# A change to a kernel

A Trainium2 kernel in raw Bass. Each change is traced through the code before it is run; then its result is given, and at the end why.

## The inputs

From the reference program:

~~~python
D_MODEL = 1024
BATCH = 1
SEQ = 512
DEPTH = 1
HEAD_DIM = 64
FOX_HEADS = 8
SB_HEADS = 4
POOL_GROUPS = 4
POOL_WINDOWS = (2, 4, 8, 16)
POOL_GROUP_DIM = 64
FOX_W = FOX_HEADS * HEAD_DIM
SB_W = SB_HEADS * HEAD_DIM
POOL_W = POOL_GROUPS * POOL_GROUP_DIM
D_MIX = FOX_W + POOL_W + SB_W
Q_BLOCK = 128
EPS = 1e-6
NEG = -1e30
IN_SPLITS = (
    FOX_W, FOX_W, FOX_W, FOX_W,
    FOX_HEADS,
    POOL_W, POOL_W,
    SB_W, SB_W, SB_W, SB_W,
)
D_IN = sum(IN_SPLITS)
DEPTH_2 = 2
N_A_LAYERS = DEPTH_2 // 2
N_B_LAYERS = DEPTH_2 - N_A_LAYERS
M_HEADS = 4
M_DV = D_MODEL // M_HEADS
M_DK = M_DV // 2
M_CHUNK = 64
GATE_CAP = 15.0
M_QK_W = M_HEADS * M_DK
M_V_W = M_HEADS * M_DV
M_IN_COLS = 2 * M_QK_W + 2 * M_V_W + 2 * M_HEADS
M_SPLITS = [M_QK_W, 2 * M_QK_W, 2 * M_QK_W + M_V_W, 2 * M_QK_W + 2 * M_V_W, 2 * M_QK_W + 2 * M_V_W + M_HEADS]
A_HEAD_DIM = 64
A_Q_HEADS = D_MODEL // A_HEAD_DIM
A_KV_HEADS = 4
A_GROUP = A_Q_HEADS // A_KV_HEADS
WINDOW = 128
PLE_DIM = 256
def setup_inputs(seed=0):
    out = dict(first_inputs(seed))
    for name, value in second_inputs(seed + 1).items():
        if name != "x":
            out[name + "_2"] = value
    return out
def setup_inputs(seed=0):
    import zlib
    import numpy as np
    out = dict(_drawn_inputs(seed))
    spreads = {}
    factors = {'norm_g': 4.388,
     'q_norm_g': 31.036,
     'k_norm_g': 26.308,
     'pool_scale': 22.882,
     'a_b_igate_2': 200.0,
     'a_head_norm_g_2': 200.0,
     'kv_b_2': 8.0,
     'b_b_q_2': 47.857,
     'b_sinks_2': 8.0,
     'b_b_o_2': 4.247,
     'ple_b_gate_2': 8.0,
     'a_b_fgate_2': 8.0}
    for name, (base, spread) in spreads.items():
        noise = np.random.default_rng([zlib.crc32(name.encode()), seed]).standard_normal(out[name].shape)
        drawn = base * np.exp(spread * noise) if base else spread * noise
        out[name] = __import__('jax').numpy.asarray(drawn.astype(out[name].dtype))
    for name, factor in factors.items():
        out[name] = (out[name] * factor).astype(out[name].dtype)
    return out
~~~

## The kernel

This version passes the check below. Parts that the changes do not touch are left out, as marked.

~~~python
from contextlib import ExitStack
import numpy as np
import concourse.bass as bass
from concourse import mybir
F32 = mybir.dt.float32
F32R = mybir.dt.float32r
I32 = mybir.dt.int32
BF16 = mybir.dt.bfloat16
ACT = mybir.ActivationFunctionType
ALU = mybir.AluOpType
P = 128
T = 512
NT = T // P
D = 1024
KD = D // P
D_FF = 4 * D
HALF_FF = D_FF // 2 // P
HD = 64
# ... lines 19 to 22 left out
PAD = POOL_WINDOWS[-1]
ROPE_DIM, ROPE_THETA = 16, 500000.0
ROPE_APART = 32
ALPHA = float((2 * 2) ** 0.25)
EPS, LN_EPS, CAP = 1e-6, 1e-5, 15.0
QK_SCALE = HD ** -0.5
NEG = -1e30
RAW_SLOTS, W_SLOTS = 2, 4
# ... lines 31 to 36 stand in the diff
PACKED_AT = {0: 0, 1: T, 3: T + 3 * P, 2: 2 * T}
PACKED = 2 * T + 2 * P
OUT1_ORDER = (0, 1, 2, 3, 6, 7, 4, 5)
_MLP = [("proj{0}a", 4, 0.25, "act"), ("up{0}a", 16, 1, "act"), ("down{0}a", 8, 2, "dve"), ("up{0}b", 16, 1, "act"),
        ("down{0}b", 8, 2, "dve"), ("proj{0}b", 4, 0.25, "act"), ("gate{0}", 8, 1, "dve")]
PHASES = [("qk1", 8, 1, "dve"), ("sbfg1", 11, 1, "act"), ("v1", 4, 1, "act"),
          ("late1", 6, 1, "act"), ("out1", 8, 1, "dve"),
# ... lines 44 to 50 stand in the diff
        self.first, self.tiles, self.per_tile, self.reader = first, tiles, per_tile, reader
        self.blocks = int(tiles * per_tile)
        self.last = first + self.blocks
        self.act_before, self.dve_before = act_before, dve_before
        self.before = act_before if reader == "act" else dve_before
        self.bank_read = {}
def plan():
    out, block, act, dve, held = {}, 0, 0, 0, {}
    for name, tiles, per_tile, reader in PHASES:
# ... lines 60 to 66 stand in the diff
        dve += tiles * (reader == "dve")
    return out, block
PLAN, N_BLOCKS = plan()
def constant_columns():
# ... lines 71 to 81 left out
    count = np.minimum(np.arange(PAD)[None, None, :] + 1.0, window[:, :, None])
# ... lines 83 to 103 left out
PARAM_WIDTHS = [("norm_g", 8), ("b_f", 1), ("q_norm_g", 1), ("k_norm_g", 1), ("pool_scale", 2), ("b_gates", 2),
                ("head_g", 8), ("b_rope", 10), ("sinks", Q_HEADS), ("b_o", 8),
                ("mix_g0", 8), ("mix_b0", 8), ("mlp_g0", 8), ("mlp_b0", 8), ("ple_b0", 8),
                ("mix_g1", 8), ("mix_b1", 8), ("mlp_g1", 8), ("mlp_b1", 8), ("ple_b1", 8), ("w_pool", 2 * P), ("b_v", 2 * P)]
PARAM_AT = {}
for _name, _width in PARAM_WIDTHS:
# ... lines 110 to 115 stand in the diff
        step(i, i)
    if full > 2:
        with eng.Fori(1, full) as g:
            for j in range(group):
                step(g * group + j, j)
    elif full == 2:
        for j in range(group):
            step(group + j, j)
    if full:
        for j in range(n - full * group):
            step(full * group + j, j)
def early(i, n):
    return isinstance(i, int) and i < n
def build(nc, x, weights, constants, params, positions, ple_in, out):
    with ExitStack() as ctx:
        def sb(name, shape, dt=F32, where=None):
            if where is None:
                return ctx.enter_context(nc.sbuf_tensor(name, shape, dt, side="right"))
            return where.enter_context(nc.sbuf_tensor(name, shape, dt, side="left"))
        def sem(name):
            return ctx.enter_context(nc.semaphore(name))
        X = sb("X", [P, KD, T])
        A_hi = sb("A_hi", [P, KD, T], F32R, ctx)
        A_lo = sb("A_lo", [P, KD, T], F32R, ctx)
        W_raw = sb("W_raw", [P, RAW_SLOTS, KD * P])
        W_hi = sb("W_hi", [P, W_SLOTS, KD * P], F32R, ctx)
        W_lo = sb("W_lo", [P, W_SLOTS, KD * P], F32R, ctx)
        CONST = sb("CONST", [P, CONSTANTS.shape[1]])
        PARAM = sb("PARAM", [P, N_PARAMS])
        SUM, SQSUM = sb("SUM", [P, T]), sb("SQSUM", [P, T])
        SQ = sb("SQ", [P, 2, T])
        MEAN = sb("MEAN", [P, T])
        COS, SIN = sb("COS", [P, T]), sb("SIN", [P, T])
        MIX = sb("MIX", [P, 2, T])
        SMALL = sb("SMALL", [P, 64])
# ... lines 151 to 158 left out
        with ExitStack() as part:
# ... lines 160 to 170 left out
            with ExitStack() as sub:
# ... lines 172 to 175 left out
                PR, PT = sb("PR", [P, 2, T], F32, sub), sb("PT", [P, 4, T], F32, sub)
# ... lines 177 to 186 left out
        with ExitStack() as part:
# ... lines 188 to 193 left out
            DEC = sb("DEC", [P, M_HEADS, PACKED], F32, part)
# ... lines 195 to 203 left out
            QK3 = sb("QK3", [P, 10, T], F32, part)
            V3 = sb("V3", [P, NT, 2, P], F32, part)
            RAWQ = sb("RAWQ", [P, 2, T], F32, part)
# ... lines 207 to 209 left out
            B_hi, B_lo = sb("B_hi", [P, KD, T], F32R, part), sb("B_lo", [P, KD, T], F32R, part)
# ... lines 211 to 220 left out
        PS = ctx.enter_context(nc.psum_tensor("PS", [P, 8, T], F32))
# ... lines 222 to 224 left out
        def param(name, i=0, rows=slice(None)):
            at = PARAM_AT[name][0]
            return PARAM[rows, at + i:at + i + 1]
# ... lines 228 to 232 left out
        w_hi, w_lo = sem("w_hi"), sem("w_lo")
        raw_hi, raw_lo = sem("raw_hi"), sem("raw_lo")
        block_done = sem("block_done")
        sums_read = {"act": sem("sums_read_act"), "dve": sem("sums_read_dve")}
        by_act, by_dve = sums_read["act"], sums_read["dve"]
        a_hi, a_lo = sem("a_hi"), sem("a_lo")
# ... lines 239 to 266 left out
        m_tanh, m_capped, m_soft, m_log_f, m_shifted, m_rows, m_cols_turned, m_cols = (
            sem("m_" + n) for n in ("tanh", "capped", "soft", "log_f", "shifted", "rows", "cols_turned", "cols"))
        m_spread, m_dec, m_scored, m_w, m_weighed, m_var, m_sd, m_normed, m_turned = (
            sem("m_" + n) for n in ("spread", "dec", "scored", "w", "weighed", "var", "sd", "normed", "turned"))
        m_scaled = sem("m_scaled")
        late_gates = sem("late_gates")
# ... lines 273 to 278 stand in the diff
                self.pairs, self.keys, self.column = pairs, keys, column
                self.scored = sem(name + "_scored")
# ... lines 281 to 287 left out
                self.read_by_dve = sem(name + "_read_by_dve")
# ... lines 289 to 292 left out
                self.shared = sem(name + "_shared")
                self.steps = per_pair * pairs
# ... lines 295 to 297 left out
            return 0, (i + 1) * P
        def swa_keys(i):
# ... lines 300 to 307 stand in the diff
        def fox_width(g):
            return sum(width for at, i, width in fox_blocks(g))
        FOX = Attention("fox", 4, 3, fox_keys, lambda i, h: 2 * i + h)
        SWA = Attention("swa", 8, NT, swa_keys, lambda i, h: NT * h + i)
# ... lines 312 to 328 left out
        def packed(buffer, slot, j=None, skip=0, width=None):
# ... lines 330 to 347 left out
        class Own:
# ... lines 349 to 354 left out
            def wait(self):
                n = self.n
                if self.loop is not None:
                    n = self.start + (self.n - self.start) + self.loop * self.per
                self.eng.wait_ge(self.s, n)
# ... lines 360 to 365 left out
        A_STAGE = {n: i for i, n in enumerate(["norm", "mixed1", "x1", "mixed2", "ln0", "ln1", "ple0", "mixed3",
# ... lines 367 to 369 left out
        def _(sp):
            sp.dma_start(W_raw[:, 0, :], weights[0]).then_inc(w_in[0], 16)
            sp.dma_start(PARAM[:, 0:KD], params[:, 0:KD]).then_inc(g_in, 16)
            for part in range(X_PARTS):
                tiles = slice(part * KD // X_PARTS, (part + 1) * KD // X_PARTS)
                sp.dma_start(X[:, tiles, :], x[:, tiles, :]).then_inc(x_in[part], 16)
            sp.dma_start(W_raw[:, 1, :], weights[1]).then_inc(w_in[1], 16)
            sp.dma_start(CONST[:, 0:FIRST_CONSTANTS], constants[:, 0:FIRST_CONSTANTS]).then_inc(c_in, 16)
            sp.dma_start(PARAM[:, KD:], params[:, KD:]).then_inc(p_in, 16)
            def fetch(n, s):
                if early(n, RAW_SLOTS):
# ... lines 381 to 387 stand in the diff
            sp.wait_ge(half_embedded, 1)
            sp.dma_start(out[KD - 1][:, HALVES[0]], X[:, KD - 1, HALVES[0]]).then_inc(out_done, 16)
            sp.wait_ge(by_dve, PLAN["gate1"].before + KD)
            sp.dma_start(out[KD - 1][:, HALVES[1]], X[:, KD - 1, HALVES[1]]).then_inc(out_done, 16)
            sp.wait_ge(out_done, 16 * (KD + 1))
        @block.gpsimd
        def _(pool):
            def split(n, s, use):
                r = s % RAW_SLOTS
                pool.wait_ge(w_in[r], 16 * (use + 1))
                if not early(n, W_SLOTS):
                    pool.wait_ge(block_done, n - W_SLOTS + 1)
                pool.tensor_tensor(HOLD[:, 1 + s:2 + s], HOLD[:, 0:1], HOLD[:, 0:1], ALU.add)
                pool.tensor_scalar(W_hi[:, s, :], W_raw[:, r, :], 1.0, 1.0, ALU.mult, ALU.mult).then_inc(w_hi, 1)
                pool.wait_ge(w_hi, n + 1)
                pool.tensor_tensor(W_lo[:, s, :], W_raw[:, r, :], W_hi[:, s, :].bitcast(F32),
                                   ALU.subtract).then_inc(w_lo, 1)
# ... lines 405 to 409 left out
            with pool.Fori(1, N_BLOCKS // W_SLOTS) as g:
                for s in range(W_SLOTS):
                    split(g * W_SLOTS + s, s, g * uses + s // RAW_SLOTS)
            for n in range(N_BLOCKS // W_SLOTS * W_SLOTS, N_BLOCKS):
                split(n, n % W_SLOTS, n // RAW_SLOTS)
# ... lines 415 to 421 stand in the diff
                    if i in ph.bank_read:
                        reader, count = ph.bank_read[i]
                        pe.wait_ge(sums_read[reader], count)
                def low_products(k):
                    if k == 0 and apart:
                        pe.wait_ge(x1_lo, 1)
                    else:
                        pe.wait_ge(a_lo, ready_at + k + (0 if apart else 1))
                    moving = X1_lo[:] if k == 0 and apart else lo[:, k, :]
                    for i in range(WOVEN):
                        slot = (ph.first + i) % W_SLOTS
                        done = pe.matmul(PS[:, i, :], W_hi[:, slot, k * P:k * P + P], moving, start=False,
                                         stop=k == KD - 1)
                        if k == KD - 1:
                            done.then_inc(block_done, 1)
# ... lines 437 to 459 left out
                def tile_by_halves(j):
# ... lines 461 to 463 left out
                    for half, bank in zip(HALVES, HALF_BANKS):
                        for k in range(KD):
# ... lines 466 to 468 left out
                            done = pe.matmul(PS[:, bank, half], W_hi[:, slot, w], lo[:, k, half], start=False,
                                             stop=k == KD - 1)
                        done.then_inc(half_gated if half is HALVES[0] else block_done, 1)
                def tile(i, j):
# ... lines 473 to 484 left out
                    else:
                        pe.wait_ge(sums_read[ph.reader], ph.before + i - ACC + 1)
                    for b in range(per):
                        slot = (ph.first + j * per + b) % W_SLOTS
                        pe.wait_ge(w_lo, i * per + (ph.first + b + 1))
# ... lines 490 to 495 stand in the diff
                            first, last = at == 0, at == per * KD - 1
                            pe.matmul(PS[:, bank, :], W_hi[:, slot, w], hi[:, kk, :], start=first, stop=False)
                            pe.matmul(PS[:, bank, :], W_lo[:, slot, w], hi[:, kk, :], start=False, stop=False)
                            done = pe.matmul(PS[:, bank, :], W_hi[:, slot, w], lo[:, kk, :], start=False, stop=last)
                        done.then_inc(block_done, 1)
# ... lines 501 to 507 left out
            def value_product(phase, finished):
                ph, banks = PLAN[phase], VALUE_BANKS[phase]
                def multiply(b, t, k):
                    slot, tokens = (ph.first + b) % W_SLOTS, slice(t * P, t * P + P)
                    w = slice(k % 2 * T, k % 2 * T + T)
                    if k == 0 and banks[t] in ph.bank_read:
                        reader, count = ph.bank_read[banks[t]]
# ... lines 515 to 519 left out
                for b in range(ph.tiles - 1):
                    pe.wait_ge(w_lo, ph.first + b + 1)
                    for k in (2 * b, 2 * b + 1):
                        for t in range(NT):
                            done = multiply(b, t, k)
# ... lines 525 to 527 left out
                for t in range(NT):
                    for k in (2 * b, 2 * b + 1):
                        done = multiply(b, t, k)
                    done.then_inc(block_done if t == NT - 1 else finished, 1)
            def window_values(between):
                ph, banks = PLAN["v3"], VALUE_BANKS["v3"]
                def multiply(b, t, k):
# ... lines 535 to 537 left out
                    first, last = k == 0 and t % 2 == 0, k == KD - 1
# ... lines 539 to 572 left out
            def raw_product():
# ... lines 574 to 608 left out
                for i in range(1, ph.tiles):
# ... lines 610 to 613 left out
                    for k in range(KD):
# ... lines 615 to 618 left out
                        done = pe.matmul(PS[:, bank, :], W_lo[:, slot, w], R_hi[:, k, :], start=False, stop=k == KD - 1)
                        if i == 3 and k == 3:
                            spread_rstd(0)
                    done.then_inc(block_done, 1)
# ... lines 623 to 633 left out
                pe.matmul(bank, HEAD_MEAN_R[:], SQ_hi[:, i % 2, :], start=True, stop=False)
                pe.matmul(bank, HEAD_MEAN_R[:], SQ_lo[:, i % 2, :], start=False, stop=True).then_inc(qk_ms, 1)
# ... lines 636 to 641 stand in the diff
                    mm = pe.transpose(PS[:, share_bank(S, p), i * P:i * P + P], wide[:, i * P:i * P + P], const("ident"))
                mm.then_inc(S.spread, 1)
            def weigh_step(S, p, i, values, moving):
                keys_from, width = S.keys(i)
# ... lines 646 to 651 left out
            def forgetting_attention():
                def scores(g):
                    p = g // 3
                    if g >= 2:
                        pe.wait_ge(FOX.exped, 2 * (g - 1))
                    elif g == 1:
                        pe.wait_ge(by_act, PLAN["v1"].before + 2)
                    for at, i, width in fox_blocks(g):
                        for h in range(2):
                            half = slice(h * HD, h * HD + HD)
                            pe.matmul(PS[:, score_bank(g, h), at:at + width], QK[half, p, i * P:i * P + P],
                                      QK[half, p + 4, 0:width], start=at == 0, stop=False, skip_group_check=True)
                    for at, i, width in fox_blocks(g):
                        for h in range(2):
                            half = slice(h * HD, h * HD + HD)
                            pe.matmul(PS[:, score_bank(g, h), at:at + width], ONE_B[half, :], NEG_C[half, 2 * p + h, 0:width],
                                      start=False, stop=False, skip_group_check=True)
                    for at, i, width in fox_blocks(g):
                        for h in range(2):
                            mm = pe.matmul(PS[:, score_bank(g, h), at + width - P:at + width], IDENT_B[:], FOX_MASK_B[:],
                                           start=False, stop=True, skip_group_check=True)
                    mm.then_inc(FOX.scored, 1)
# ... lines 674 to 710 left out
                spread_inverse(FOX, FOX.pairs - 1)
                late_tile(1, 2, range(2, KD))
            def window_attention():
                def scores(g):
# ... lines 715 to 726 stand in the diff
                    for i in (2 * c, 2 * c + 1):
                        first, width = swa_keys(i)
                        for h in range(2):
                            half = slice(h * HD, h * HD + HD)
                            mm = pe.matmul(PS[:, score_bank(g, h), window_columns(i)], QK3[half, p + 2, i * P:i * P + P],
                                           QK3[half, p // 4, first:first + width], start=False, stop=True,
                                           skip_group_check=True)
                    mm.then_inc(SWA.scored, 1)
                def copied(v):
                    pe.wait_ge(SWA.read_by_dve if v % 2 else SWA.read_by_act, v // 2 + 1)
                def transposes(v):
# ... lines 738 to 740 left out
                    else:
                        pe.wait_ge(by_dve, PLAN["v3"].before + v + 1)
# ... lines 743 to 745 left out
                def weigh(v):
                    p, i = v // NT, v % NT
                    copied(v)
                    if i == 0 and p:
                        pe.wait_ge(mix_ready, 3 * KD + p)
# ... lines 751 to 770 stand in the diff
            def pool_product(c):
                pe.wait_ge(pooled, c + 1)
                at = PARAM_AT["w_pool"][0] + c * P
                pe.matmul(PS[:, 7 - c, :], PARAM[:, at:at + P], POOLED[:, c, :], start=True, stop=True).then_inc(pool_done, 1)
            def late_tile(i, bank, tiles=range(KD)):
                ph = PLAN["late1"]
                slot = (ph.first + i) % W_SLOTS
                pe.wait_ge(w_lo, ph.first + i + 1)
                for k in tiles:
# ... lines 780 to 782 left out
                    done = pe.matmul(PS[:, bank, :], W_hi[:, slot, w], A_lo[:, k, :], start=False, stop=k == KD - 1)
                if tiles[-1] == KD - 1:
                    done.then_inc(block_done, 1)
# ... lines 786 to 790 left out
            def stick_breaking():
                def scores(c):
                    if c == 0:
                        pe.wait_ge(mix_ready, KD + FOX_HEADS // 2)
                    for j in range(NT):
                        if c == 0 and j == 2:
                            pe.wait_ge(by_act, late + 2)
                        for h in (2 * c, 2 * c + 1):
                            half = slice(h % 2 * HD, h % 2 * HD + HD)
                            mm = pe.matmul(packed_scores(h, j), SBK[half, c, j * P:j * P + P], SBQ[half, c, j * P:T],
                                           start=j != 3, stop=True, skip_group_check=True)
                    for j in range(NT):
                        for h in (2 * c, 2 * c + 1):
                            mm = pe.matmul(packed_scores(h, j)[:, 0:P], IDENT_B[:], BEFORE_B[:], start=False, stop=True,
                                           skip_group_check=True)
                    mm.then_inc(sb_scored, 1)
                def sums(h):
                    def add(part, j):
# ... lines 809 to 879 left out
                def scores(h):
                    if h >= 2:
                        pe.wait_ge(m_w, h)
                    for j in (1, 3, 2, 0):
                        if h == 0 and j == 0:
                            pe.wait_ge(by_act, PLAN["out2"].act_before)
                        mm = pe.matmul(memory_scores(h, j), MQK[:, 2 * h + 1, j * P:j * P + P], MQK[:, 2 * h, j * P:T],
                                       start=j != 3, stop=True, skip_group_check=True)
                    mm.then_inc(m_scored, 1)
# ... lines 889 to 919 left out
            def layer_stats(n):
# ... lines 921 to 931 left out
                spread_columns(MEAN_AT, 4).then_inc(mean_ready, 1)
                project(l, half, 2, 1)
# ... lines 934 to 942 stand in the diff
                ph = PLAN[f"proj{l}" + half]
                slot, bank = ph.first % W_SLOTS, PROJECTION_BANKS[i]
                if k == 0:
                    if i == 0:
                        pe.wait_ge(p_lo, l + 1)
                        pe.wait_ge(w_lo, ph.first + 1)
                    if bank in ph.bank_read:
                        reader, count = ph.bank_read[bank]
                        pe.wait_ge(sums_read[reader], count)
# ... lines 952 to 955 left out
                if k == 1:
                    mm.then_inc(block_done if i == ph.tiles - 1 else proj_part, 1)
# ... lines 958 to 985 left out
            pe.wait_ge(by_act, PLAN["o2"].before + KD - 1)
# ... lines 987 to 989 left out
            from_a("out2", "mixed2", woven=True,
                   between=lambda k: [turn_memory(f) for f in between_tiles.get(k, ())])
            layer_stats(0)
            mlp(0)
# ... lines 994 to 1000 stand in the diff
        @block.scalar
        def _(act):
            own = Own(act, act_own)
            held, tables = [0], [8]
            def sums(phase, step):
                ph = PLAN[phase]
                def tile(i, j):
                    act.wait_ge(block_done, (i + 1) * int(ph.per_tile) + ph.first)
                    step(i, PS[:, j % ACC, :], ph.before + i)
                grouped(act, ph.tiles, tile, ACC)
            def split(source, k, stage, ready, at):
                act.wait_ge(ready, at)
                act.activation(A_hi[:, k, :], source, ACT.Copy).then_inc(a_hi, 1)
# ... lines 1014 to 1101 left out
            def widen(S, p):
                order = "p (i h) -> p i h" if S is FOX else "p (h i) -> p i h"
# ... lines 1104 to 1109 left out
            def forgetting_attention():
                def exponent(g, h):
# ... lines 1112 to 1114 left out
                    for first, i, width in fox_blocks(g):
                        at = FOX.column(i, h)
                        last = act.activation(PR[:, h, first:first + width], PS[:, score_bank(g, h), first:first + width],
# ... lines 1118 to 1134 left out
                widen(FOX, FOX.pairs - 1)
            def window_attention():
# ... lines 1137 to 1142 stand in the diff
                    act.wait_ge(SWA.maxed, v // 2 + 1)
                    if v >= 4:
                        act.wait_ge(SWA.turned, v - 3)
                    act.activation(PR3[:, v % 4, h * width:h * width + width], PS[:, score_bank(v // 2, h), window_columns(i)],
                                   ACT.Exp, bias=SMALL[:, at:at + 1],
# ... lines 1148 to 1154 left out
                for g in range(2 * SWA.pairs):
                    p, c = g // 2, g % 2
                    exponent(2 * g, 0)
                    if g >= 2:
                        copy(2 * g - 2)
                    exponent(2 * g, 1)
                    exponent(2 * g + 1, 0)
                    exponent(2 * g + 1, 1)
                    if g == 1:
                        copy(0)
                    if c == 0 and p:
                        widen(SWA, p - 1)
                    if c:
                        act.wait_ge(SWA.sink_in, p + 1)
# ... lines 1169 to 1174 stand in the diff
            def stick_breaking():
                def weights(h):
                    later = slice(PACKED_AT[1], PACKED)
# ... lines 1178 to 1181 left out
                def softplus_pair(c):
# ... lines 1183 to 1185 left out
                    for h in (2 * c, 2 * c + 1):
                        z = packed(ATT, h % 2)
                        own(act.activation(z, packed_scores(h), ACT.Abs))
                        own.wait()
# ... lines 1190 to 1299 left out
            def layer_norm(n, g, b, stage):
# ... lines 1301 to 1313 left out
                for k in range(KD):
# ... lines 1315 to 1318 left out
                    if k == 3:
                        act.activation(X[:, 0, :], X[:, 0, :], ACT.Identity, scale=param(g, 0),
                                       bias=param(b, 0)).then_inc(x_home, 1)
# ... lines 1322 to 1342 left out
            def embed(l):
# ... lines 1344 to 1358 left out
                for i in range(KD - 1):
                    act.wait_ge(block_done, ph.first + i + 1)
# ... lines 1361 to 1363 left out
                act.wait_ge(block_done, ph.last)
                gate(KD - 1, PS[:, HALF_BANKS[1], HALVES[1]], None)
# ... lines 1366 to 1377 stand in the diff
            sums("sbfg1", gates_sb_pool)
            act.wait_ge(by_act, PLAN["v1"].before)
            act.activation(G1[:, 0:4, :], G1[:, 0:4, :], ACT.Silu).then_inc(late_gates, 1)
            def fox_gate_rows():
# ... lines 1382 to 1386 left out
                act.dma_start(SIN[:].bitcast(I32), positions.broadcast_to([P, T])).then_inc(pos_in, 16)
# ... lines 1388 to 1419 left out
            squares("out2", 0, 0)
            layer_norm(0, "mix_g0", "mix_b0", "ln0")
# ... lines 1422 to 1428 stand in the diff
            layer_norm(2, "mix_g1", "mix_b1", "ln2")
            mlp(1)
            embed(1)
        @block.vector
        def _(dve):
            own = Own(dve, dve_own)
            def low_part(k, stage_at, source, count=None):
                dve.wait_ge(a_hi, (k if count is None else count) + (stage_at + 1))
                dve.tensor_tensor(A_lo[:, k, :], source, A_hi[:, k, :].bitcast(F32), ALU.subtract).then_inc(a_lo, 1)
# ... lines 1438 to 1614 left out
            def window_attention():
                stage_at = KD * A_STAGE["mixed3"]
# ... lines 1617 to 1629 left out
                def copy(v):
# ... lines 1631 to 1634 left out
                    dve.tensor_copy(PT3[:, v % 4, 0:width], PS[:, 7, 0:width]).then_inc(SWA.read_by_dve, 1)
                def sinks(p):
                    dve.wait_ge(SWA.maxed, 2 * (p + 1))
                    dve.tensor_tensor(by_head(8), by_head(0), sink_pair(p).unsqueeze(2).broadcast_to([P, 2, NT]),
                                      ALU.add).then_inc(SWA.sink_in, 1)
                def inverse(p):
# ... lines 1641 to 1643 left out
                    own.wait()
                    dve.reciprocal(total, total).then_inc(SWA.inverted, 1)
                def mix(p):
                    dve.wait_ge(SWA.spread, p + 1)
                    dve.tensor_copy(SHARE3[:], PS[:, share_bank(SWA, p), :]).then_inc(SWA.shared, 1)
                    dve.wait_ge(SWA.shared, p + 1)
                    if p:
# ... lines 1651 to 1656 stand in the diff
                window_values(1)
                for g in range(2 * SWA.pairs):
# ... lines 1659 to 1666 left out
                        inverse(p - 1)
                    if c and p:
# ... lines 1669 to 1674 stand in the diff
                mix(SWA.pairs - 1)
                low_part(SWA.pairs - 1, stage_at, MIX[:, 0, :])
            def pool(c):
                if c == 0:
                    dve.wait_ge(by_act, PLAN["sbfg1"].act_before + 7)
# ... lines 1680 to 1682 left out
                for s in range(steps):
                    rows = slice(HD, P) if s == steps - 1 else slice(0, P)
                    own.wait()
# ... lines 1686 to 1688 left out
                own.wait()
# ... lines 1690 to 1877 left out
            def matrix_memory():
# ... lines 1879 to 1930 left out
                low_part(2, 24, MIX[:, 0, :])
                norm_scales(M_HEADS - 1, 1)
                for f in range(4, KD):
                    mix(f)
                    low_part(f - 1, 24, MIX[:, (f - 1) % 2, :])
# ... lines 1936 to 1953 stand in the diff
                dve.tensor_copy(MINUS_R[:, 0, :], const("minus_later"))
                dve.tensor_copy(MINUS_R[:, 1, :], const("minus_one")).then_inc(minus_in, 1)
# ... lines 1956 to 1993 left out
def _blocks(w):
    k, m = w.shape
    if m % P:
        w = np.concatenate([w, np.zeros((k, P - m % P), w.dtype)], 1)
        m = w.shape[1]
    return w.reshape(k // D, KD, P, m // P, P).transpose(3, 0, 2, 1, 4).reshape(-1, P, D)
def _token_blocks(w):
    k = D // w.shape[1]
    return w.reshape(KD // k, k, P, D // k).transpose(0, 2, 1, 3).reshape(KD // k, P, D)
def _columns(v):
    return np.asarray(v).reshape(-1, P).T
def lay_out(a):
# ... lines 2006 to 2013 left out
    q_cols = np.concatenate([np.arange(h * HD, h * HD + HD) for h in Q_ORDER])
    half, rest = ROPE_DIM // 2, ROPE_DIM + ROPE_APART - ROPE_DIM // 2
    in_head = np.concatenate([np.arange(0, half), np.arange(ROPE_DIM, rest), np.arange(half, ROPE_DIM), np.arange(rest, HD)])
    q_rope = np.concatenate([h * HD + in_head for h in Q_ORDER])
    k_rope = np.concatenate([h * HD + in_head for h in range(256 // HD)])
    stream = [_blocks(w) for w in (fq, fk, ff, sq, sk, px, fg)] + [_token_blocks(fv)]
# ... lines 2020 to 2022 left out
    def mlp(l):
# ... lines 2024 to 2028 left out
        for s in (0, half):
            yield _blocks(up[:, s:s + half])
            yield _blocks(down[s:s + half])
# ... lines 2032 to 2039 stand in the diff
        c[at:at + v.size, 0] = v
        return c
# ... lines 2042 to 2084 left out
~~~

## The check

Each version is built for the chip and then run in the instruction-level simulator with its race detector on. The run must end, and the outputs must be finite and agree with the reference within bounds. A version can fail by a data race, a semaphore race, a deadlock, NaN or inf, wrong values, a read of memory that it has not written, or a refusal by the build. The simulator fills memory that was never written with NaN and refuses most reads of bytes that still belong to an earlier tile.

## Change 1, to the kernel above

~~~diff
--- before.py
+++ after.py
@@ -31,6 +31,9 @@
 X_PARTS = 4
 WOVEN = 3
 ACC = 4
+ROPE_TILES = (0, 2, 3, 4, 5, 1, 6, 7, 8, 9)
+ROPE_FIRST = 4
+ROPED_FOR_PAIR = (2, 3, 4, 5, 7, 8, 9, 10)
 PROJECTION_BANKS = (0, 1, 3, 7)
 VALUE_BANKS = {"v1": (4, 5, 6, 7), "v2a": (1, 2, 3, 0), "v2b": (4, 5, 6, 7), "v3": (6, 7)}
 VALUE_BANKS.update({f"proj{l}{half}": PROJECTION_BANKS for l in range(2) for half in "ab"})
@@ -44,7 +47,7 @@
           ("qk2", 9, 1, "act"), ("v2a", 4, 1, "act"), ("v2b", 4, 1, "act"), ("o2", 8, 1, "act"),
           ("out2", 8, 1, "dve")]
 PHASES += [(n.format(0), t, b, e) for n, t, b, e in _MLP]
-PHASES += [("rope3", 10, 1, "act"), ("v3", 2, 1, "dve"), ("out3", 8, 1, "dve")]
+PHASES += [("rope3", 4, 1, "act"), ("v3", 2, 1, "dve"), ("rope3b", 6, 1, "act"), ("out3", 8, 1, "dve")]
 PHASES += [(n.format(1), t, b, e) for n, t, b, e in _MLP]
 class Phase:
     def __init__(self, first, tiles, per_tile, act_before, dve_before, reader):
@@ -60,7 +63,7 @@
         ph = out[name] = Phase(block, tiles, per_tile, act, dve, reader)
         ph.bank_read = dict(held)
         banks = VALUE_BANKS.get(name, [i % ACC for i in range(tiles)])
-        if name != "late1":
+        if name not in ("late1", "rope3b"):
             held.update({bank: (reader, ph.before + i + 1) for i, bank in enumerate(banks)})
         block += out[name].blocks
         act += tiles * (reader == "act")
@@ -110,6 +113,12 @@
     PARAM_AT[_name] = (sum(w for _, w in PARAM_AT.values()), _width)
 N_PARAMS = sum(w for _, w in PARAM_WIDTHS)
 Q_ORDER = [(2 * g + half) * 4 + j for g in range(2) for j in range(4) for half in range(2)]
+FILL_UNITS = (5, 5, 5, 5, 4, 4, 4, 4, 4, 4, 4)
+OUT3_EARLY = {11: (0, 1), 12: (2, 3), 13: (4,), 15: (5,)}
+def filling(g):
+    first = sum(FILL_UNITS[:g])
+    return [(u // KD, u % KD) for u in range(first, first + FILL_UNITS[g])] if g < len(FILL_UNITS) else []
+FILLED_IN = [next(g for g in range(len(FILL_UNITS)) if (n, KD - 1) in filling(g)) for n in range(len(ROPE_TILES) - ROPE_FIRST)]
 def grouped(eng, n, step, group=4):
     full = n // group
     for i in range(min(n, group)):
@@ -273,6 +282,7 @@
         x1_hi, x1_lo = sem("x1_hi"), sem("x1_lo")
         half_gated, half_embedded = sem("half_gated"), sem("half_embedded")
         HALVES, HALF_BANKS = (slice(0, 2 * P), slice(2 * P, T)), (3, 5)
+        halves_swapped = sem("halves_swapped")
         rope_swapped, roped, window_set = sem("rope_swapped"), sem("roped"), sem("window_set")
         class Attention:
             def __init__(self, name, pairs, per_pair, keys, column):
@@ -300,8 +310,13 @@
             return (0, P) if i == 0 else ((i - 1) * P, 2 * P)
         MEAN_AT, RSTD_AT = 48, 60
         O_BANK, SPREAD_BANK = 1, 0
+        FILL_BANK = 0
         def share_bank(S, p):
-            return 6 if S is SWA and p == SWA.pairs - 1 else SPREAD_BANK
+            if S is FOX:
+                return SPREAD_BANK
+            return 6 if p == SWA.pairs - 1 else 7
+        def raw_rope(n):
+            return (RAWQ[:, 1, :], MIX[:, 1, :])[n % 2]
         FOX_GROUPS = [[(0, 0), (P, 1)], [(0, 2)], [(0, 3)]]
         def fox_blocks(g):
             return [(at, i, (i + 1) * P) for at, i in FOX_GROUPS[g % 3]]
@@ -381,7 +396,29 @@
                     return
                 sp.wait_ge(w_lo, n - RAW_SLOTS + 1)
                 sp.dma_start(W_raw[:, s, :], weights[n]).then_inc(w_in[s], 16)
-            grouped(sp, N_BLOCKS, fetch, RAW_SLOTS)
+            def fetches(first, last):
+                whole, end = -(-first // RAW_SLOTS), last // RAW_SLOTS
+                for n in range(first, min(last, whole * RAW_SLOTS)):
+                    fetch(n, n % RAW_SLOTS)
+                if whole < end:
+                    with sp.Fori(whole, end) as g:
+                        for s in range(RAW_SLOTS):
+                            fetch(g * RAW_SLOTS + s, s)
+                for n in range(max(first, end * RAW_SLOTS), last):
+                    fetch(n, n % RAW_SLOTS)
+            def swap_halves(n):
+                sp.wait_ge(by_act, PLAN["rope3b"].act_before + n + 1)
+                if n >= 2:
+                    sp.wait_ge(roped, ROPE_FIRST + n - 1)
+                for to in range(0, P, ROPE_APART):
+                    rows, swapped = slice(to, to + ROPE_APART), slice(to ^ ROPE_APART, (to ^ ROPE_APART) + ROPE_APART)
+                    sp.dma_start(SQ[rows, n % 2, :], raw_rope(n)[swapped, :]).then_inc(halves_swapped, 16)
+            ahead = PLAN["rope3b"].first + W_SLOTS + RAW_SLOTS
+            fetches(RAW_SLOTS, ahead)
+            for n in range(PLAN["rope3b"].tiles):
+                swap_halves(n)
+                fetch(ahead + n, (ahead + n) % RAW_SLOTS)
+            fetches(ahead + PLAN["rope3b"].tiles, N_BLOCKS)
             for i in range(KD - 1):
                 sp.wait_ge(by_dve, PLAN["gate1"].before + i + 1)
                 sp.dma_start(out[i], X[:, i, :]).then_inc(out_done, 16)
@@ -415,7 +452,7 @@
         @block.tensor
         def _(pe):
             def product(phase, hi, lo, ready, ready_at, beside=None, woven=False,
-                        between=None, by_halves=False, apart=False, order=range(KD)):
+                        between=None, by_halves=False, apart=False, order=range(KD), begun=0):
                 ph = PLAN[phase]
                 per = max(1, int(ph.per_tile))
                 def bank_free(i):
@@ -490,6 +527,8 @@
                         for count, k in enumerate(order):
                             kk = b * KD + k
                             at = b * KD + count
+                            if early(i, 1) and count < begun:
+                                continue
                             if early(i, 1):
                                 pe.wait_ge(ready, ready_at + at + 1)
                             w = slice(k * P, k * P + P)
@@ -636,6 +675,8 @@
             def spread_inverse(S, p):
                 wide = TO_TURN[:] if S is FOX else RAWQ[:, 0, :]
                 pe.wait_ge(S.widened, p + 1)
+                if S is SWA and p < SWA.pairs - 1:
+                    pe.wait_ge(SWA.read_by_dve, 2 * p + 3)
                 if S is FOX and p == 0:
                     pe.wait_ge(by_act, PLAN["late1"].before + 1)
                 for i in range(NT):
@@ -715,12 +756,14 @@
                     p, c = g // 2, g % 2
                     if g == 0:
                         pe.wait_ge(window_set, 1)
-                        pe.wait_ge(roped, 3)
-                        pe.wait_ge(by_act, PLAN["rope3"].before + 8)
+                        pe.wait_ge(roped, ROPED_FOR_PAIR[0])
+                        pe.wait_ge(by_act, PLAN["rope3"].before + ROPE_FIRST)
                     elif g == 1:
-                        pe.wait_ge(roped, 10)
+                        pe.wait_ge(roped, ROPE_FIRST)
                     else:
                         pe.wait_ge(SWA.exped, 4 * (g - 1))
+                        if c == 0 and ROPED_FOR_PAIR[p] > ROPE_FIRST:
+                            pe.wait_ge(roped, ROPED_FOR_PAIR[p])
                     for h in range(2):
                         pe.matmul(PS[:, score_bank(g, h), :], IDENT_B[:], WINDOW_B[:, 2 * c * P:2 * c * P + T], start=True,
                                   stop=False, skip_group_check=True)
@@ -751,20 +794,50 @@
                     width = SWA.width(v)
                     weigh_step(SWA, p, i, lambda p, j: V3[:, j, p // 4, :],
                                lambda h, at: PT3[:, v % 4, h * width + at:h * width + at + P]).then_inc(SWA.weighed, 1)
+                def fill(units):
+                    ph = PLAN["rope3b"]
+                    for n, k in units:
+                        slot = (ph.first + n) % W_SLOTS
+                        if k == 0:
+                            pe.wait_ge(w_lo, ph.first + n + 1)
+                            if n:
+                                pe.wait_ge(by_act, ph.act_before + n)
+                        w = slice(k * P, k * P + P)
+                        pe.matmul(PS[:, FILL_BANK, :], W_hi[:, slot, w], B_hi[:, k, :], start=k == 0, stop=False)
+                        pe.matmul(PS[:, FILL_BANK, :], W_lo[:, slot, w], B_hi[:, k, :], start=False, stop=False)
+                        done = pe.matmul(PS[:, FILL_BANK, :], W_hi[:, slot, w], B_lo[:, k, :], start=False, stop=k == KD - 1)
+                        if k == KD - 1:
+                            done.then_inc(block_done, 1)
+                def begin_out3(tiles):
+                    ph, stage_at = PLAN["out3"], KD * A_STAGE["mixed3"]
+                    slot = ph.first % W_SLOTS
+                    for k in tiles:
+                        if k == 0:
+                            pe.wait_ge(w_lo, ph.first + 1)
+                            pe.wait_ge(by_act, PLAN["rope3b"].act_before + PLAN["rope3b"].tiles)
+                        pe.wait_ge(a_lo, stage_at + k + 1)
+                        w = slice(k * P, k * P + P)
+                        pe.matmul(PS[:, 0, :], W_hi[:, slot, w], A_hi[:, k, :], start=k == 0, stop=False)
+                        pe.matmul(PS[:, 0, :], W_lo[:, slot, w], A_hi[:, k, :], start=False, stop=False)
+                        pe.matmul(PS[:, 0, :], W_hi[:, slot, w], A_lo[:, k, :], start=False, stop=False)
                 scores(0)
                 window_values(lambda: scores(1))
                 for g in range(2 * SWA.pairs):
+                    units = filling(g)
                     transposes(2 * g)
-                    if g == 0:
-                        scores(2)
+                    if g % 2 and g > 1:
+                        spread_inverse(SWA, g // 2 - 1)
+                    fill(units[:len(units) // 2])
+                    if g % 2 and g > 1:
+                        pe.wait_ge(SWA.shared, g // 2)
                     transposes(2 * g + 1)
+                    fill(units[len(units) // 2:])
+                    begin_out3(OUT3_EARLY.get(g, ()))
+                    if g < 2 * SWA.pairs - 2:
+                        scores(g + 2)
                     if g:
                         weigh(2 * g - 2)
                         weigh(2 * g - 1)
-                        if g % 2 == 0:
-                            spread_inverse(SWA, g // 2 - 1)
-                    if 0 < g < 2 * SWA.pairs - 2:
-                        scores(g + 2)
                 weigh(SWA.steps - 2)
                 weigh(SWA.steps - 1)
                 spread_inverse(SWA, SWA.pairs - 1)
@@ -934,9 +1007,10 @@
                 spread_rstd(n + 1)
                 project(l, half, 3, 0)
                 project(l, half, 3, 1)
-            def from_a(phase, stage, beside=None, woven=False, between=None, by_halves=False, apart=False, order=range(KD)):
+            def from_a(phase, stage, beside=None, woven=False, between=None, by_halves=False, apart=False, order=range(KD),
+                       begun=0):
                 product(phase, A_hi, A_lo, a_lo, KD * A_STAGE[stage], beside=beside, woven=woven,
-                        between=between, by_halves=by_halves, apart=apart, order=order)
+                        between=between, by_halves=by_halves, apart=apart, order=order, begun=begun)
             def from_embedded(phase, beside=None, woven=False):
                 product(phase, B_hi, B_lo, a_lo, KD * A_STAGE["ple0"], beside=beside, woven=woven)
             def project(l, half, i, k):
@@ -994,7 +1068,7 @@
             embed(0)
             from_embedded("rope3", woven=True)
             window_attention()
-            from_a("out3", "mixed3")
+            from_a("out3", "mixed3", begun=sum(len(tiles) for tiles in OUT3_EARLY.values()))
             layer_stats(2)
             mlp(1)
             embed(1)
@@ -1137,6 +1211,13 @@
                 def mixed(p):
                     act.wait_ge(mix_ready, 3 * KD + p + 1)
                     act.activation(A_hi[:, p, :], MIX[:, 0, :], ACT.Copy).then_inc(a_hi, 1)
+                def take_rope(n):
+                    ph = PLAN["rope3b"]
+                    act.wait_ge(block_done, ph.first + n + 1)
+                    if n >= 2:
+                        act.wait_ge(roped, ROPE_FIRST + n - 1)
+                    act.activation(raw_rope(n), PS[:, FILL_BANK, :], ACT.Identity,
+                                   bias=param("b_rope", ROPE_TILES[ROPE_FIRST + n])).then_inc(by_act, 1)
                 def exponent(v, h):
                     p, i, width = v // NT, v % NT, SWA.width(v)
                     at = SWA.column(i, h)
@@ -1169,6 +1250,9 @@
                         act.activation(SMALL[:, 8:16], SMALL[:, 8:16], ACT.Exp).then_inc(SWA.sinked, 1)
                         if p:
                             mixed(p - 1)
+                    for n, filled in enumerate(FILLED_IN):
+                        if g == filled + 1:
+                            take_rope(n)
                 copy(SWA.steps - 2)
                 widen(SWA, SWA.pairs - 1)
                 mixed(SWA.pairs - 1)
@@ -1366,12 +1450,13 @@
             def rope(i, bank, at):
                 if i >= 2:
                     act.wait_ge(roped, i - 1)
+                tile = ROPE_TILES[i]
                 for to in range(0, P, ROPE_APART):
                     rows, swapped = slice(to, to + ROPE_APART), slice(to ^ ROPE_APART, (to ^ ROPE_APART) + ROPE_APART)
                     last = act.activation(PS[rows, 4 + i % 2, :], bank[swapped], ACT.Identity,
-                                          bias=param("b_rope", i, swapped))
+                                          bias=param("b_rope", tile, swapped))
                 last.then_inc(rope_swapped, 1)
-                act.activation(RAWQ[:, i % 2, :], bank, ACT.Identity, bias=param("b_rope", i)).then_inc(by_act, 1)
+                act.activation(RAWQ[:, i % 2, :], bank, ACT.Identity, bias=param("b_rope", tile)).then_inc(by_act, 1)
             first_norm()
             for n in (0, 1):
                 head_squares(n)
@@ -1422,7 +1507,7 @@
             mlp(0)
             embed(0)
             sums("rope3", rope)
-            act.wait_ge(roped, 10)
+            act.wait_ge(roped, ROPE_FIRST)
             load_table(ACT.Exp)
             window_attention()
             squares("out3", 2, 1)
@@ -1651,6 +1736,17 @@
                         dve.wait_ge(a_lo, stage_at + p)
                     dve.wait_ge(SWA.weighed, NT * (p + 1))
                     dve.tensor_tensor(MIX[:, 0, :], PS[:, O_BANK, :], SHARE3[:], ALU.mult).then_inc(mix_ready, 1)
+                def rope_filled(n):
+                    tile = ROPE_TILES[ROPE_FIRST + n]
+                    s = 1.0 if tile < 2 else QK_SCALE
+                    dve.wait_ge(by_act, PLAN["rope3b"].act_before + n + 1)
+                    own(dve.scalar_tensor_tensor(out=QK3[:, tile, :], in0=raw_rope(n), scalar=s, in1=COS[:], op0=ALU.mult,
+                                                 op1=ALU.mult))
+                    dve.wait_ge(halves_swapped, 64 * (n + 1))
+                    own(dve.scalar_tensor_tensor(out=SQ[:, n % 2, :], in0=SQ[:, n % 2, :], scalar=s, in1=SIN[:], op0=ALU.mult,
+                                                 op1=ALU.mult))
+                    own.wait()
+                    dve.tensor_tensor(QK3[:, tile, :], QK3[:, tile, :], SQ[:, n % 2, :], ALU.add).then_inc(roped, 1)
                 maxima(0)
                 maxima(1)
                 window_values(0)
@@ -1669,6 +1765,9 @@
                         mix(p - 1)
                     if c == 0 and p >= 2:
                         low_part(p - 2, stage_at, MIX[:, 0, :])
+                    for n, filled in enumerate(FILLED_IN):
+                        if g == filled + 2:
+                            rope_filled(n)
                 copy(SWA.steps - 1)
                 inverse(SWA.pairs - 1)
                 low_part(SWA.pairs - 2, stage_at, MIX[:, 0, :])
@@ -1936,18 +2035,19 @@
                 low_part(KD - 1, 24, MIX[:, (KD - 1) % 2, :])
             def rope():
                 ph = PLAN["rope3"]
-                for i in range(10):
-                    s = 1.0 if i < 2 else QK_SCALE
+                for i in range(ROPE_FIRST):
+                    tile = ROPE_TILES[i]
+                    s = 1.0 if tile < 2 else QK_SCALE
                     dve.wait_ge(rope_swapped, i + 1)
                     if i:
                         dve.wait_ge(roped, i)
                     own(dve.scalar_tensor_tensor(out=PS[:, 4 + i % 2, :], in0=PS[:, 4 + i % 2, :], scalar=s, in1=SIN[:],
                                                  op0=ALU.mult, op1=ALU.mult))
                     dve.wait_ge(by_act, ph.before + i + 1)
-                    own(dve.scalar_tensor_tensor(out=QK3[:, i, :], in0=RAWQ[:, i % 2, :], scalar=s, in1=COS[:],
+                    own(dve.scalar_tensor_tensor(out=QK3[:, tile, :], in0=RAWQ[:, i % 2, :], scalar=s, in1=COS[:],
                                                  op0=ALU.mult, op1=ALU.mult))
                     own.wait()
-                    dve.tensor_tensor(QK3[:, i, :], QK3[:, i, :], PS[:, 4 + i % 2, :], ALU.add).then_inc(roped, 1)
+                    dve.tensor_tensor(QK3[:, tile, :], QK3[:, tile, :], PS[:, 4 + i % 2, :], ALU.add).then_inc(roped, 1)
             def copy_constants():
                 dve.wait_ge(c_rest, 16)
                 dve.tensor_copy(HEAD_MEAN_R[:], const("head_mean")).then_inc(head_mean_in, 1)
@@ -2032,8 +2132,10 @@
         yield proj[1:2]
         yield _blocks(a["ple_w_gate_2"][l])
     stream += list(mlp(0))
-    stream += [_blocks(w) for w in (a["kv_w_2"][:, k_rope], a["b_w_q_2"][0][:, q_rope])]
-    stream += [_token_blocks(a["kv_w_2"][:, 256:512]), _blocks(a["b_w_o_2"][0][q_cols])]
+    rotary = np.concatenate([a["kv_w_2"][:, k_rope], a["b_w_q_2"][0][:, q_rope]], 1)
+    rotary = np.concatenate([rotary[:, tile * P:tile * P + P] for tile in ROPE_TILES], 1)
+    stream += [_blocks(rotary[:, :ROPE_FIRST * P]), _token_blocks(a["kv_w_2"][:, 256:512]), _blocks(rotary[:, ROPE_FIRST * P:])]
+    stream += [_blocks(a["b_w_o_2"][0][q_cols])]
     stream += list(mlp(1))
     def col(v, at=0):
         c = np.zeros((P, 1), np.float32)
~~~

### Trace

1. The diff, in order.
 - Constants: `ROPE_TILES`, `ROPE_FIRST = 4`, `ROPED_FOR_PAIR`.
 - Phases: `rope3` shrinks to 4 tiles, and `rope3b` (6 tiles, "act") follows `v3`. `held` skips `rope3b`.
 - `FILL_UNITS`, `OUT3_EARLY`, `filling`, `FILLED_IN`.
 - New semaphore `halves_swapped`, `FILL_BANK = 0`, `share_bank` now 7 or 6 for SWA, and `raw_rope` on RAWQ slot 1 and MIX slot 1.
 - SP: fetches are split into ranges, and `swap_halves` DMAs into SQ.
 - PE: `begun`, extra waits in `spread_inverse`, `roped` thresholds, `fill`, `begin_out3`, loop order.
 - ACT: `take_rope`. The `rope` tile order and the `roped` wait change.
 - DVE: `rope_filled`, and `rope` over 4 tiles.
 - Host: weight stream reordered.

2. Weight order. The stream gives 4 rotary blocks, 2 value blocks, 6 rotary blocks, then `b_w_o_2`. The phases have 4, 2, 6, 8 blocks. Tile identities match: `QK3[:, tile, :]`, the bias and the scale (`tile < 2`) all use ROPE_TILES. This agrees.

3. Does SP starve the pipeline? Let F = rope3b.first, so `ahead` = F+6. Before `swap_halves(0)`, all blocks up to F+5 are fetched. The last of these waits for `w_lo` F+4, meaning block F+3 has been split, which needs `block_done` F. That is v3 finished, with no fill needed. `fetch(ahead + n)` waits for `w_lo` F+n+5, which needs block F+n done, that is, fill n. It already precedes `by_act` in swap n. No cycle arises here. The ranges in `fetches` cover each n once with matching slot parity, so odd `ahead` is handled as well.

4. Fill timing. The cumulative units are 5, 10, 15, 20, 24, 28, 32, 36, 40, 44, 48. Last units 7, 15, 23, 31, 39, 47 give FILLED_IN = [1, 3, 4, 6, 8, 10]. `take_rope` therefore runs at the end of ACT groups 2, 4, 5, 7, 9, 11. `rope_filled` runs at the end of DVE groups 3, 5, 6, 8, 10, 12.

5. Are the QK3 tiles ready? `roped` reaches 5, 6, 7, 8, 9, 10 at those DVE groups. Pair 4 needs 7: `scores(8)` is issued by PE in group 6, and DVE reaches 7 in group 6. Pair 7 needs 10 in PE group 12, and DVE gives it in group 12. Pair 4 reads K tile 1, the sixth in ROPE_TILES, and Q tile 6, the seventh, so 7 is right. A deadlock would follow only if DVE's maximum for group g+2 stood before `rope_filled` in group g. The index of that call is in left-out lines, so this remains open.

6. Bank 0 and bank 7. `fill` starts after `scores(0)` waited for `by_act` rope3.before+4, so bank 0 has been read. Fill n waits for `act_before + n`, so take n-1 is over. `begin_out3` waits for all six takes before its start matmul. In bank 7, the spread for pair p waits for `read_by_dve` 2p+3, meaning odd step 4p+5 has been copied, and the next odd transpose waits for `shared` p+1. Both reuses close. For `mix(p)`, `weighed` 4(p+1) comes from PE group 2p+2, before the group 2p+3 wait.

7. Early out3 work. The tiles are 0-1, 2-3, 4, 5, six in all, and `begun` is 6. The product skips those and continues with `start` false. Low parts 1, 3, 4, 5 come in DVE groups 6, 10, 12, 14, no later than PE groups 11, 12, 13, 15. This closes.

8. Data buffers of the swap. Raw slots alternate: take n≥2 waits for `roped` 4+n-1, which is tile n-2 done. That tile's DVE work waited for its DMAs, so the DMAs had read the slot. SQ slot n%2 has the same guard in `swap_halves`. The four 32-row DMAs cover all partitions, exchanging neighbours. Data reuse with two slots is sound.

9. The semaphore is shared, though: each of four DMAs adds 16 to `halves_swapped`, and DVE does `dve.wait_ge(halves_swapped, 64 * (n + 1))`. Can swap n+1 add before swap n has landed and been observed? The printed guard for swap n+1 is `by_act` for take n+1 and, from the third on, `roped` 4+n, that is, tile n-1 done. Neither orders DVE's wait for swap n.

10. Taking pairs by group. Swap 0 then 1: take 1 ends ACT group 4, after `widen(SWA, 1)` in that group. The printed tail shows `inverse(p - 1)` on DVE ahead of `mix`; `rope_filled(0)` stands in DVE group 3. If `widen` waits for that inverse (left out), the pair is ordered.

11. Swap 1 then 2 is the tight one. Take 2 is ACT group 5, and `rope_filled(1)` is the end of DVE group 5. Before take 2, ACT waits for `sink_in` 3, `mixed(1)` needs `mix_ready` 3·KD+2 from `mix(1)`, fill 2 needs PE group 4, and `roped` 5 is tile 0. `mix(1)` stands before `rope_filled(1)` in DVE group 5. None of these proves that DVE has passed the wait for 128.

12. On SP, `fetch(ahead + 1)` lies between these swaps, with a wait for `w_lo` F+6. That proves fill 1 is done, not the swap 1 DMAs. Then swap 2 waits for `by_act` act_before+3 and `roped` 5, both reachable with swap 1 in flight. Its four DMAs add 64 to the same semaphore.

13. Does queue order close it? The Trainium skill on DMA bandwidth and descriptors says completion is not FIFO per issuing engine, and that two in-flight DMAs sharing one semaphore let a threshold be met by the later one's increments. With the first 64 in, increments of swap 1 and of swap 2 together can reach 128 while some rows of SQ slot 1 have not landed. DVE would read them.

14. Later pairs: take 3 in ACT group 7 follows `mix(2)` of DVE group 7, after `rope_filled(2)` in group 6. Takes 4 and 5 (groups 9, 11) likewise follow tiles 3 and 4 (groups 8, 10) through `mixed`. Only 1→2 is exposed, because FILLED_IN has 3 and 4 adjacent.

15. Weighing. The bank reuse, weight stream and early out3 sums hold. The wait for 128 has no order against swap 2's increments. A semaphore race is forecast. The consequent stale SQ read is the data side of the same fault. A group-order deadlock depends on an unseen index and ranks below.

Verdict before the run: it fails with a semaphore race (chance of passing: 22 in 100).

### Result

The version deadlocked.

~~~text
DeadlockException: Deadlock detected!
simulate(): machine quiescent with 13 timeline(s) still parked — deadlock:
  Core 0: ACT waits for DVE, DVE waits for PE, PE waits for ACT.
  The program has branches, so an instruction said to be still to come may never run.
  Core 0: ACT is stuck at I-8317 (EventSemaphore, just before kernel.py:1183): swa_inverted (Sem234) is 1 and must be >= 2. DVE I-10132 (Reciprocal, kernel.py:1730) would add 1, but comes 3 instructions after I-10127, where DVE is stuck; 6 more instructions would add to it.
  Core 0: DVE is stuck at I-10127 (EventSemaphore, just before kernel.py:1720): swa_turned (Sem230) is 7 and must be >= 8. PE I-4930 (Matmult, kernel.py:787) would add 1, but comes 7 instructions after I-4921, where PE is stuck; 24 more instructions would add to it.
  Core 0: PE is stuck at I-4921 (Matmult, kernel.py:806): sums_read_act (Sem118) is 91 and must be >= 92. ACT I-8320 (Activation, kernel.py:1219) would add 1, but comes 2 instructions after I-8317, where ACT is stuck; 28 m
~~~

## Trying a fix

The message, cut after PE's third partner, has PE short of `sums_read_act` 92: fill 2 waits for take 1. `FILL_UNITS` totals 15 before group 3, whose first two units are (1, 7) and (2, 0). Unit (2, 0) precedes `transposes(7)`, so DVE's copy lacks `swa_turned` 8 and cannot reach the reciprocal. ACT's `widen(SWA, 1)` in group 4 needs `swa_inverted` 2 and precedes take 1. Thus the fourth 5 closes the ring. A repair must end fill 1 one group before fill 2 starts; moving one unit does so without moving ACT or DVE calls. Step 9's shared count also needs cure: take 1 moves to ACT group 3, beside `rope_filled(0)`. Each swap should therefore follow the previous tile's `roped`, which DVE raises after its wait.

~~~diff
--- before.py
+++ after.py
@@ -114,5 +114,5 @@
 N_PARAMS = sum(w for _, w in PARAM_WIDTHS)
 Q_ORDER = [(2 * g + half) * 4 + j for g in range(2) for j in range(4) for half in range(2)]
-FILL_UNITS = (5, 5, 5, 5, 4, 4, 4, 4, 4, 4, 4)
+FILL_UNITS = (5, 5, 6, 4, 4, 4, 4, 4, 4, 4, 4)
 OUT3_EARLY = {11: (0, 1), 12: (2, 3), 13: (4,), 15: (5,)}
 def filling(g):
@@ -409,6 +409,6 @@
             def swap_halves(n):
                 sp.wait_ge(by_act, PLAN["rope3b"].act_before + n + 1)
-                if n >= 2:
-                    sp.wait_ge(roped, ROPE_FIRST + n - 1)
+                if n:
+                    sp.wait_ge(roped, ROPE_FIRST + n)
                 for to in range(0, P, ROPE_APART):
                     rows, swapped = slice(to, to + ROPE_APART), slice(to ^ ROPE_APART, (to ^ ROPE_APART) + ROPE_APART)
~~~

The units still total 48, and `FILLED_IN` becomes [1, 2, 4, 6, 8, 10]. Take 1 in ACT group 3 needs only the spread that PE group 3 issues before its fill, so fill 2 can start. Swap n now waits for `roped` 4+n, while block F+6 was fetched behind swap 0, so no fetch starves early `out3`. Left-out waits, or a buffer race on MIX, SQ or PSUM that the deadlock hid, remain the risk. Chance of passing: 66 in 100.

The patched version passed the check.

The run passed with both edits together; neither was tested alone, and nothing ran on a chip. The patch cures the cycle. Swap n now waits for tile n-1, giving up overlap of two swaps. "Without moving ACT or DVE calls" is false: `FILLED_IN[1]` drops from 3 to 2, which moves `take_rope(1)` from ACT group 4 to 3 and `rope_filled(1)` from DVE group 5 to 4. "A repair must" is false: (2,0) behind `transposes(7)` would break this ring too, though that was not run. Nor does "the fourth 5" close the ring: with 4 there, group 3's first half stays (1,7), (2,0). "Needs only the spread" holds of PE's work in group 3 alone: take 1 also waits for fill 1, which ends in group 2, and ACT must first pass the `exponent` calls and `mixed(0)`.

## Why change 1 failed

The deciding rule comes from the code and the message: an in-order engine cannot reach an increment behind its own blocked wait. Before the change, all ten rope tiles were finished ahead of the window loop, so no product in it waited for a take. The Trainium skill on debugging hangs lists unsatisfiable semaphore waits as a cause, so a chip would hang too.

The trace in hindsight. Step 6 stopped short at "Fill n waits for `act_before + n`, so take n-1 is over." That holds as a bank guard, but the step never asked whether take n-1 could run in time. Step 5 was false in saying that a deadlock would follow "only if" DVE's maximum stood before `rope_filled`: the reported ring passes through neither. Step 4 listed only each tile's last group, not where the next tile begins. The printed DVE tail, `copy(SWA.steps - 1)` then `inverse(SWA.pairs - 1)`, suggested that an inverse stands behind the copy of its pair's last transpose; the loop's own copy is left out. Step 15 ranked only a deadlock through the unseen index, and its forecast of a semaphore race as the result was wrong.

The shared-semaphore suspicion of steps 9 to 14 agrees with the Trainium skill on DMA descriptors, and no printed line orders swap 2's increments after DVE's wait for swap 1. Take 1, which releases swap 1, never ran before the stop, so that race was not run. In the patched version swap n waits for `roped` at `ROPE_FIRST + n`, which DVE raises after its wait for swap n-1. The extra increments are thus ordered after that wait, and one semaphore is enough.

To carry over. When work woven into a pipelined loop waits for another engine's evacuation, write down the group of each item's first unit and compare it with where the evacuation stands. Then follow what that engine must pass first, and check that none of it needs work behind the new wait.
